# A change to a kernel

A Trainium2 kernel in raw Bass. Each change is traced through the code before it is run; then its result is given, and at the end why.

## The inputs

From the reference program:

~~~python
D_MODEL = 1024
BATCH = 1
SEQ = 512
DEPTH = 1
MIX_WIDTH = D_MODEL
CONV_WIDTH = D_MODEL // 2
CONV_GROUPS = 8
CONV_GROUP_DIM = CONV_WIDTH // CONV_GROUPS
CONV_KSIZE = 31
GMLP_WIDTH = MIX_WIDTH - CONV_WIDTH
GMLP_HEADS = 8
GMLP_HEAD_DIM = GMLP_WIDTH // GMLP_HEADS
CHUNK = 128
N_GROUPS = 4
EXPERTS_PER_GROUP = 8
N_EXPERTS = N_GROUPS * EXPERTS_PER_GROUP
TOP_K_INNER = 2
D_EXPERT = D_MODEL // 4
N_MOD = 6
EPS = 1e-6
kernel_name = "hybrid_conv_gmlp_hmoe_block"
_drawn_inputs = setup_inputs
def setup_inputs(seed: int = 0) -> dict:
    key = jax.random.key(seed)
    ks = jax.random.split(key, 24)
    f32 = jnp.float32
    L, D = DEPTH, D_MODEL
    n = lambda k, shape, s: jax.random.normal(k, shape, f32) * s
    return {
        "x": n(ks[0], (BATCH, SEQ, D), 1.0),
        "c": n(ks[1], (BATCH, D), 1.0),
        "w_ada": n(ks[2], (L, D, N_MOD * D), 0.5 * D ** -0.5),
        "b_ada": n(ks[3], (L, N_MOD * D), 0.01),
        "g_mix": 1.0 + n(ks[4], (L, D), 0.02),
        "w_in": n(ks[5], (L, D, 2 * MIX_WIDTH), D ** -0.5),
        "conv_w": n(ks[6], (L, CONV_KSIZE, CONV_WIDTH), CONV_KSIZE ** -0.5),
        "conv_b": n(ks[7], (L, CONV_WIDTH), 0.01),
        "conv_ln_g": 1.0 + n(ks[8], (L, CONV_GROUPS, CONV_GROUP_DIM), 0.02),
        "conv_ln_b": n(ks[9], (L, CONV_GROUPS, CONV_GROUP_DIM), 0.01),
        "sgu_ln_g": 1.0 + n(ks[10], (L, GMLP_HEADS, GMLP_HEAD_DIM), 0.02),
        "sgu_ln_b": n(ks[11], (L, GMLP_HEADS, GMLP_HEAD_DIM), 0.01),
        "sgu_w": n(ks[12], (L, GMLP_HEADS, CHUNK, CHUNK), CHUNK ** -0.5),
        "sgu_b": 1.0 + n(ks[13], (L, GMLP_HEADS, CHUNK), 0.1),
        "w_out": n(ks[14], (L, MIX_WIDTH, D), MIX_WIDTH ** -0.5),
        "g_ffn": 1.0 + n(ks[15], (L, D), 0.02),
        "w_coarse": n(ks[16], (L, D, N_GROUPS), D ** -0.5),
        "b_coarse": n(ks[17], (L, N_GROUPS), 0.01),
        "w_fine": n(ks[18], (L, N_GROUPS, D, EXPERTS_PER_GROUP), D ** -0.5),
        "b_fine": n(ks[19], (L, N_GROUPS, EXPERTS_PER_GROUP), 0.01),
        "w_gate": n(ks[20], (L, N_EXPERTS, D, D_EXPERT), D ** -0.5),
        "w_up": n(ks[21], (L, N_EXPERTS, D, D_EXPERT), D ** -0.5),
        "w_down": n(ks[22], (L, N_EXPERTS, D_EXPERT, D), D_EXPERT ** -0.5),
        "g_final": 1.0 + n(ks[23], (D,), 0.02),
    }
def setup_inputs(seed=0):
    import zlib
    import numpy as np
    out = dict(_drawn_inputs(seed))
    spreads = {}
    factors = {'b_ada': 4.465,
     'g_mix': 7.957,
     'conv_b': 8.0,
     'conv_ln_g': 8.0,
     'conv_ln_b': 64.0,
     'sgu_ln_g': 8.0,
     'sgu_ln_b': 8.0,
     'sgu_b': 3.194,
     'g_ffn': 5.961,
     'b_coarse': 8.0,
     'b_fine': 8.0,
     'g_final': 8.541}
    for name, (base, spread) in spreads.items():
        noise = np.random.default_rng([zlib.crc32(name.encode()), seed]).standard_normal(out[name].shape)
        drawn = base * np.exp(spread * noise) if base else spread * noise
        out[name] = __import__('jax').numpy.asarray(drawn.astype(out[name].dtype))
    for name, factor in factors.items():
        out[name] = (out[name] * factor).astype(out[name].dtype)
    return out
~~~

## The kernel

This version passes the check below. Parts that the changes do not touch are left out, as marked.

~~~python
from contextlib import ExitStack, contextmanager
import concourse.bass as bass
from concourse import mybir
P = 128
F32 = mybir.dt.float32
F16 = mybir.dt.float16
I32 = mybir.dt.int32
U32 = mybir.dt.uint32
ALU = mybir.AluOpType
ACT = mybir.ActivationFunctionType
AX_X = mybir.AxisListType.X
def build_block(nc, x, c, w_ada, b_ada, g_mix, w_in, conv_w, conv_b, conv_ln_g, conv_ln_b,
                sgu_ln_g, sgu_ln_b, sgu_w, sgu_b, w_out, g_ffn, w_coarse, b_coarse,
                w_fine, b_fine, w_gate, w_up, w_down, g_final, out):
    S, D = x.shape[1], x.shape[2]
    KC = D // P
    T = S // P
    CW = conv_w.shape[2]
    CT = CW // P
    TAPS = conv_w.shape[1]
    PAD = TAPS - 1
    HEADS = sgu_w.shape[1]
    HD = CW // HEADS
    G = w_coarse.shape[2]
    EG = w_fine.shape[3]
    NE = G * EG
    DE = w_gate.shape[3]
    FC = DE // P
    NV = TAPS + 5 + 2
    HALF = D // 2
    SLOTS = 64
    NR = G + NE
    EPS = 1e-6
    RING = 6
    N_CONST = 6
    SLOT_W = 2 * KC * DE + FC * D
    GU_W = 2 * KC * DE
    ADA_BUFS = 5
    ROUND = 4 * HALF
    ROUNDS = w_ada.shape[2] // ROUND
    AHEAD = 4
    OOB = 2 * S * 2
    XG = 4
    YB = 3
    ROWS = 12
    assert (S, D, CW, HD, NE, DE, OOB) == (512, 1024, 512, 64, 32, 256, 2048)
    xn_rows = nc.dram_tensor("xn_rows", [S, D], F32).ap()
    y_rows = nc.dram_tensor("y_rows", [2 * 2 * S, HALF], F32).ap()
    with ExitStack() as ctx:
        def sb(name, shape, dt=F32):
            return ctx.enter_context(nc.sbuf_tensor(name, shape, dt))
        def sem(name):
            return ctx.enter_context(nc.semaphore(name))
        ps = ctx.enter_context(nc.psum_tensor("ps", [P, 8, HALF], F32))
        ring = sb("ring", [P, RING * SLOT_W])
        work = sb("work", [P, 12288])
        x_sb = sb("x_sb", [P, T, D])
        mod2 = sb("mod2", [P, HALF])
        ident = sb("ident", [P, P])
        ones = sb("ones", [P, P])
        group_mean = sb("group_mean", [P, P])
        slot_iota = sb("slot_iota", [P, P])
        before16 = sb("before16", [P, P], F16)
        ones16 = sb("ones16", [P, P], F16)
        w_router = sb("w_router", [P, KC, NR])
        conv_c = sb("conv_c", [P, CT, NV])
        b_router = sb("b_router", [P, NR])
        c_col = sb("c_col", [P, KC])
        logits = sb("logits", [P, T, NR])
        gffn_col = sb("gffn_col", [P, KC])
# ... lines 71 to 77 left out
        stat = sb("stat", [P, 8, T])
        def ring_at(off, n):
            return ring[:, off:off + n]
        def ada_buf(b):
            return ring_at(b * ROUND, ROUND)
# ... lines 83 to 88 left out
        h_t = ring_at(o + 8192, KC * S).rearrange("p (k n) -> p k n", k=KC)
# ... lines 90 to 104 left out
        xn = work[:, 0:4096].rearrange("p (t n) -> p t n", t=T)
        sig = work[:, 4096:5120].rearrange("p (b n) -> p b n", b=2)
        w_sgu_raw = work[:, 5120:6144].rearrange("p (h n) -> p h n", h=HEADS)
        conv_raw = work[0:NV, 6144:6656]
        fine_raw = work[:, 6656:6912].rearrange("p (g k e) -> p g k e", g=G, k=KC)
        coarse_raw = work[:, 6912:6944].rearrange("p (k g) -> p k g", k=KC)
# ... lines 111 to 114 left out
        def rt(n, dt=F32):
            a = work[:, o[0]:o[0] + n]
            o[0] += n
            return a if dt == F32 else a.bitcast(dt)
# ... lines 119 to 157 left out
        acc = ring_at(T * 2 * D, T * D).rearrange("p (t n) -> p t n", t=T)
        gfin = ring_at(T * 3 * D, D)
# ... lines 160 to 162 left out
        consts_in = sem("consts_in")
# ... lines 164 to 179 left out
        xn_ready = sem("xn_ready")
        conv_c_turned = sem("conv_c_turned")
        conv_c_ready = sem("conv_c_ready")
        xn_turned = sem("xn_turned")
        xnt_ready_dve = sem("xnt_ready_dve")
        xnt_ready_act = sem("xnt_ready_act")
# ... lines 186 to 191 left out
        h_dve = sem("h_dve")
# ... lines 193 to 248 left out
        down_done = sem("down_done")
        y_ready = sem("y_ready")
        scattered = [sem(f"scattered{b}") for b in range(YB)]
        ov_place = sem("ov_place")
        ov_free = sem("ov_free")
# ... lines 254 to 269 left out
        tokens_here = sem("tokens_here")
        all_scattered = sem("all_scattered")
        gfin_in = sem("gfin_in")
        gt2_spread = sem("gt2_spread")
        gt2_ready = sem("gt2_ready")
        y_in = [sem(f"y_in{t}") for t in range(T)]
        x3_ready = sem("x3_ready")
        x3_squared = sem("x3_squared")
        x3_root = sem("x3_root")
        x3_rstd = sem("x3_rstd")
        x3_normed = sem("x3_normed")
        out_ready = sem("out_ready")
        out_stored = sem("out_stored")
        x_rows = x.rearrange("b (t p) d -> (b t) p d", p=P)
        out_rows = out.rearrange("b (t p) d -> (b t) p d", p=P)
        ada_v = w_ada.rearrange("l (p k) n -> (l p) k n", k=KC)
        win_dram = w_in.rearrange("l (k p) n -> (l p) k n", k=KC)
        wout_dram = w_out.rearrange("l (m p) n -> (l p) m n", p=P)
        gate_dram = w_gate.rearrange("l e (p k) f -> (l e) p (k f)", k=KC)
        up_dram = w_up.rearrange("l e (p k) f -> (l e) p (k f)", k=KC)
        down_dram = w_down.rearrange("l e (c p) n -> (l e) p c n", p=P)
        def col_of(v):
            return v.rearrange("l (p k) -> (l p) k", k=KC)
        def load_gate_up(eng, e, slot, done):
            base = ring[:, slot * SLOT_W:(slot + 1) * SLOT_W]
            eng.dma_start(base[:, 0:GU_W // 2], gate_dram[e]).then_inc(done, 16)
            eng.dma_start(base[:, GU_W // 2:GU_W], up_dram[e]).then_inc(done, 16)
        def load_down(eng, e, slot, done):
            base = ring[:, slot * SLOT_W:(slot + 1) * SLOT_W]
            eng.dma_start(base[:, GU_W:SLOT_W].rearrange("p (c n) -> p c n", c=FC),
                          down_dram[e]).then_inc(done, 16)
        def load_expert(eng, e, slot, done):
            load_gate_up(eng, e, slot, done)
            load_down(eng, e, slot, done)
        block = ctx.enter_context(nc.Block())
        @contextmanager
        def extra_blocks(eng, e):
            blocks = eng.value_load(block_info[0:1, 0, bass.ds(e, 1)], min_val=0, max_val=S // SLOTS)
            with eng.If(blocks > 1):
                before = eng.value_load(block_info[0:1, 1, bass.ds(e, 1)], min_val=0, max_val=2 * S // SLOTS)
                with eng.Fori(1, blocks) as j:
                    yield before + j - 1
        @block.sync
        def _(sp):
            for t in range(T):
                sp.dma_start(x_sb[:, t, :], x_rows[t]).then_inc(x_in[t], 16)
            def ada_unit(n):
                b = n % ADA_BUFS
                if n >= ADA_BUFS:
                    sp.wait_ge(ada_used, n - ADA_BUFS + 1)
                r, k = n // KC, n % KC
                sp.dma_start(ada_buf(b), ada_v[:, k, r * ROUND:(r + 1) * ROUND]).then_inc(ada_in[b], 16)
            for n in range(KC):
                ada_unit(n)
            for q, dst, first in ((0, win_a, 0), (1, win_g, CW), (3, win_v, 3 * CW), (2, win_u, 2 * CW)):
                sp.dma_start(dst, win_dram[:, :, first:first + CW]).then_inc(win_in[q], 16)
            for n in range(KC, ROUNDS * KC):
                ada_unit(n)
# ... lines 328 to 352 left out
            load_expert(sp, 5, 5, expert_in[5])
            def reload(e, slot, old):
                sp.wait_ge(gate_up_done, old + 1)
                sp.wait_ge(step_passed, old + 1)
                load_gate_up(sp, e, slot, expert_in[slot])
                sp.wait_ge(down_done, old + 1)
                load_down(sp, e, slot, expert_in[slot])
            with sp.Fori(0, (NE - RING) // RING) as i:
                for r in range(RING):
                    reload(RING + RING * i + r, r, RING * i + r)
            for e in range(NE - NE % RING, NE):
                reload(e, e % RING, e - RING)
            sp.wait_ge(all_scattered, 1)
            back = y_rows.rearrange("(h k t p) n -> t k p h n", h=2, k=2, p=P)
            for t in range(T):
                for k in range(2):
                    sp.dma_start(y_back[:, t, k], back[t, k]).then_inc(y_in[t], 16)
            sp.dma_start(gfin, g_final.rearrange("(o d) -> o d", o=1).to_broadcast([P, D])
                         ).then_inc(gfin_in, 16)
            for t in range(T):
                sp.wait_ge(out_ready, t + 1)
                sp.dma_start(out_rows[t], acc[:, t, :]).then_inc(out_stored, 16)
            sp.wait_ge(out_stored, 16 * T)
        @block.gpsimd
        def _(pool):
            done = [0]
            def link(ins):
                ins.then_inc(pool_order, 1)
                done[0] += 1
                pool.wait_ge(pool_order, done[0])
            link(pool.memset(eps_col[:], EPS))
            link(pool.memset(ident[:], 1.0))
            pool.affine_select(out=ident[:], in_=ident[:], compare_op=ALU.is_equal, fill=0.0, base=0,
                               pattern=[[1, P]], channel_multiplier=-1).then_inc(norm_ready, 1)
            pool.memset(bada_sb, 0.0).then_inc(bada_zero, 1)
# ... lines 388 to 409 left out
            pool.memset(y_pad[:, :, 0:PAD], 0.0).then_inc(pool_consts, 1)
            pool.wait_ge(consts_in, 16 * N_CONST)
            link(pool.tensor_copy(w_router[:, :, 0:G], coarse_raw))
            for g in range(G):
# ... lines 414 to 422 left out
            link(pool.memset(xg_x, 0.0))
            def gather(e, b, r, wait_buffer):
                pool.wait_ge(rows_ready, e + 1)
                if wait_buffer:
                    pool.wait_ge(xg_turned, e - XG + 1)
                pool.sem_inc(pool_go, 1)
                pool.indirect_dma_start(
                    xg[0:SLOTS, b].rearrange("p k n -> p (k n)"), None, xn_rows,
                    bass.IndirectOffsetOnAxis(row_idx[0:SLOTS, r, 0:1], 0),
                    bounds_check=S - 1, oob_is_err=False).then_inc(gathered[b], 16)
            def scatter(e, b, r):
                pool.wait_ge(y_ready, e + 1)
                pool.sem_inc(pool_go, 1)
                pool.indirect_dma_start(
                    y_rows, bass.IndirectOffsetOnAxis(row_idx[:, r, 1:2], 0), y_exp[:, b], None,
                    bounds_check=4 * S - 1, oob_is_err=False).then_inc(scattered[b], 16)
            for b in range(2):
                pool.wait_ge(xn2_stored[b], 16 * T // 2)
            for e in range(AHEAD + 1):
                gather(e, e % XG, e % ROWS, e >= XG)
            pool.sem_inc(ov_free, 1)
            pool.wait_ge(routed, 1)
            def extra(e):
                with extra_blocks(pool, e) as n:
                    pool.wait_ge(ov_rows, n + 1)
                    pool.sem_inc(pool_go, 1)
                    pool.indirect_dma_start(
                        xg_x[0:SLOTS].rearrange("p k n -> p (k n)"), None, xn_rows,
                        bass.IndirectOffsetOnAxis(row_idx_x[0:SLOTS, 0:1], 0),
                        bounds_check=S - 1, oob_is_err=False).then_inc(ov_gathered, 16)
                    pool.wait_ge(ov_y, n + 1)
                    pool.sem_inc(pool_go, 1)
                    pool.indirect_dma_start(
                        y_rows, bass.IndirectOffsetOnAxis(row_idx_x[:, 1:2], 0), y_exp_x, None,
                        bounds_check=4 * S - 1, oob_is_err=False).then_inc(ov_scattered, 16)
                    pool.wait_ge(ov_scattered, 16 * n + 16)
                    pool.sem_inc(ov_free, 1)
            for e in range(2):
                if e:
                    gather(e + AHEAD, (e + AHEAD) % XG, (e + AHEAD) % ROWS, e + AHEAD >= XG)
                extra(e)
                scatter(e, e % YB, e % ROWS)
            with pool.Fori(0, 2) as i:
                for r in range(ROWS):
                    e = 2 + ROWS * i + r
                    gather(e + AHEAD, (2 + r + AHEAD) % XG, (2 + r + AHEAD) % ROWS, True)
                    extra(e)
                    scatter(e, (2 + r) % YB, (2 + r) % ROWS)
            for e in range(2 + 2 * ROWS, NE):
                if e + AHEAD < NE:
                    gather(e + AHEAD, (e + AHEAD) % XG, (e + AHEAD) % ROWS, True)
                extra(e)
                scatter(e, e % YB, e % ROWS)
            for b in range(YB):
                pool.wait_ge(scattered[b], 16 * len(range(b, NE, YB)))
            pool.sem_inc(all_scattered, 1)
        @block.scalar
        def _(act):
            done = [0]
            def link(ins):
                ins.then_inc(act_order, 1)
                done[0] += 1
                act.wait_ge(act_order, done[0])
            act.dma_start(c_col[:], col_of(c)).then_inc(c_in, 16)
            flat = "l g d -> l (g d)"
            for row, src in (
                (0, conv_w[0]), (TAPS, conv_b), (TAPS + 1, conv_ln_g.rearrange(flat)),
                (TAPS + 2, conv_ln_b.rearrange(flat)), (TAPS + 3, sgu_ln_g.rearrange(flat)),
                (TAPS + 4, sgu_ln_b.rearrange(flat)), (TAPS + 5, g_mix.rearrange("l (h n) -> (l h) n", h=2)),
            ):
                act.dma_start(conv_raw[row:row + src.shape[0]], src).then_inc(rows_in, 16)
            for dst, src in (
                (w_sgu_raw, sgu_w[0].rearrange("h t s -> t h s")),
                (gffn_col[:], col_of(g_ffn)),
                (coarse_raw, w_coarse[0].rearrange("(p k) g -> p k g", k=KC)),
                (fine_raw, w_fine[0].rearrange("g (p k) e -> p g k e", k=KC)),
                (b_router[:, 0:G], b_coarse.to_broadcast([P, G])),
                (b_router[:, G:NR], b_fine.rearrange("l g e -> l (g e)").to_broadcast([P, NE])),
            ):
                act.dma_start(dst, src).then_inc(consts_in, 16)
            act.wait_ge(c_in, 16)
            act.activation(c_col[:], c_col[:], ACT.Silu).then_inc(c_act_ready, 1)
            act.wait_ge(norm_ready, 1)
            for t in range(T):
                act.wait_ge(x_in[t], 16)
                link(act.activation(xn[:, t, :], x_sb[:, t, :], ACT.Square, accum_out=stat[:, 0, t:t + 1]))
                act.activation(stat[:, 1, t:t + 1], stat[:, 0, t:t + 1], ACT.Sqrt, bias=eps_col[:],
                               scale=1.0 / D).then_inc(x_root, 1)
            act.wait_ge(xn_turned, 1)
            for k in range(1, KC, 2):
                act.copy(h_t[:, k, :], ps[:, k, :]).then_inc(xnt_ready_act, 1)
            def mod_cols(r, rows, pairs):
                act.wait_ge(mod_rows_ready, r + 1)
                for q, v in pairs:
                    part = slice((q % 2) * P // 2, (q % 2) * P // 2 + P // 2)
                    act.dma_start(mod_col[part, v, :], rows[32 * q:32 * q + 1, :].rearrange(
                        "o (p k) -> o p k", k=KC)).then_inc(mod_cols_in[r - 1], 16)
            act.wait_ge(a1_ready, 1)
            act.wait_ge(xnt_ready_act, KC // 2)
            for k in range(1, KC, 2):
                act.activation(h_t[:, k, :], h_t[:, k, :], ACT.Identity, bias=mod1_nat[:, 0, k:k + 1],
                               scale=a1_col[:, k:k + 1]).then_inc(h_act, 1)
            for i in range(CT):
                act.wait_ge(z_done, 2 * i + 2)
                if i >= 2:
                    act.wait_ge(glu_ready, i - 1)
                act.activation(sig[:, i % 2, :], ps[:, (2 * i + 1) % 4, :], ACT.Sigmoid).then_inc(sig_ready, 1)
            def ln_square(n):
                act.wait_ge(ln_centred, n + 1)
                if n >= 1:
                    act.wait_ge(ln_var, n)
                act.activation(ln_sq, ln_yc[:, n % 2, :], ACT.Square).then_inc(ln_squared, 1)
            def ln_sqrt(n):
                act.wait_ge(ln_var, n + 1)
                if n >= 1:
                    act.wait_ge(ln_normed, n)
                act.activation(ln_root, ps[:, 6, :], ACT.Sqrt, bias=eps_col[:]).then_inc(ln_rooted, 1)
            def v_scale(n):
                act.wait_ge(ln_normed, n + 1)
                act.activation(v_t[:, n, :], v_t[:, n, :], ACT.Identity, bias=conv_c[:, n, TAPS + 4:TAPS + 5],
                               scale=conv_c[:, n, TAPS + 3:TAPS + 4]).then_inc(v_scaled, 1)
            def v_out(n):
                act.wait_ge(v_turned, n + 1)
                act.copy(v_sb[:, :, n * P:(n + 1) * P], ps[:, 7, :].rearrange("p (t n) -> p t n", t=T)
                         ).then_inc(v_ready, 1)
            for n in range(2 * CT, 4 * CT):
                act.wait_ge(z_done, n + 1)
                dst = v_t[:, n - 2 * CT, :] if n < 3 * CT else y_cat[:, n - 2 * CT, :]
                act.activation(dst, ps[:, n % 4, :], ACT.Gelu_apprx_tanh).then_inc(gelu_ready, 1)
                if n == 2 * CT:
                    mod_cols(1, mod01[:, 1], [(q, 0) for q in (2, 3)])
# ... lines 554 to 559 left out
                if 9 <= n < 11:
                    act.wait_ge(gt1_spread, n - 8)
                    act.copy(gt1b[:, (n - 9) * HALF:(n - 8) * HALF], ps[:, 7, :]).then_inc(gt1_ready, 1)
                if 11 <= n < 15:
                    v_out(n - 11)
# ... lines 565 to 570 left out
            for i in range(CT):
                act.wait_ge(ln_normed, CT + i + 1)
                act.activation(y_cat[:, i, :], y_cat[:, i, :], ACT.Silu, bias=conv_c[:, i, TAPS + 2:TAPS + 3],
                               scale=conv_c[:, i, TAPS + 1:TAPS + 2]).then_inc(conv_out, 1)
            def norm2(t):
                row = xn2[:, t % 2].rearrange("p k n -> p (k n)")
                act.wait_ge(x2_ready, 2 * t + 2)
                if t >= 2:
                    act.wait_ge(xn2_stored[t % 2], 16)
                    act.wait_ge(xn2_turned, t - 1)
                link(act.activation(row, x_sb[:, t, :], ACT.Square, accum_out=stat[:, 2, t:t + 1]))
                act.activation(stat[:, 3, t:t + 1], stat[:, 2, t:t + 1], ACT.Sqrt, bias=eps_col[:],
                               scale=1.0 / D).then_inc(x2_root, 1)
                act.wait_ge(xn2_ready, t + 1)
                act.dma_start(xn_rows[t * P:(t + 1) * P, :], row).then_inc(xn2_stored[t % 2], 16)
            def h2_out(t):
                act.wait_ge(xn2_turned, t + 1)
                act.wait_ge(a2_ready, 1)
                for k in range(KC // 2, KC):
                    act.activation(y_cat[:, k, t * P:(t + 1) * P], ps[:, 4 + k // 4, (k % 4) * P:(k % 4 + 1) * P],
                                   ACT.Identity, bias=mod_col[:, 0, k:k + 1], scale=a2_col[:, k:k + 1]
                                   ).then_inc(h2_act, 1)
# ... lines 593 to 606 left out
            act.wait_ge(gt2_spread, 1)
            act.copy(gt2_exp, ps[:, 0, :]).then_inc(gt2_ready, 1)
            def turn_out(dst, bank, used, at, got):
                act.wait_ge(used, at)
                for k in range(KC):
                    last = act.activation(dst[:, k, :], ps[:, bank, k * SLOTS:(k + 1) * SLOTS], ACT.Identity,
                                          bias=mod_col[:, 0, k:k + 1], scale=a2_col[:, k:k + 1])
                last.then_inc(got, 1)
            def silu(dst, bank, used, at, got):
                act.wait_ge(used, at)
                act.activation(dst, ps[:, bank, 0:P], ACT.Silu).then_inc(got, 1)
            def expert_step(e, b2, first, last):
                if not last:
                    if not first:
                        act.wait_ge(gate_up_done, e)
                    turn_out(xt[:, 1 - b2], 1 - b2, xg_turned, e + 2, xt_ready)
                if not first:
                    act.wait_ge(hid_ready, e)
                silu(gate_act[:, b2, :], 2 + b2, gate_up_done, e + 1, silu_ready)
                with extra_blocks(act, e) as n:
                    turn_out(xt_x, b2, ov_turned, n + 1, ov_xt)
                    silu(gate_act_x, 3 - b2, ov_gate_up, n + 1, ov_silu)
            turn_out(xt[:, 0], 0, xg_turned, 1, xt_ready)
            act.wait_ge(routed, 1)
            expert_step(0, 0, True, False)
            with act.Fori(0, 5) as i:
                for r in range(RING):
                    expert_step(1 + RING * i + r, (1 + r) % 2, False, False)
            expert_step(NE - 1, (NE - 1) % 2, False, True)
            for t in range(T):
                act.wait_ge(x3_ready, 2 * t + 2)
                link(act.activation(acc[:, t, :], x_sb[:, t, :], ACT.Square, accum_out=stat[:, 4, t:t + 1]))
                act.activation(stat[:, 5, t:t + 1], stat[:, 4, t:t + 1], ACT.Sqrt, bias=eps_col[:],
                               scale=1.0 / D).then_inc(x3_root, 1)
                act.wait_ge(x3_rstd, t + 1)
                act.activation(acc[:, t, :], x_sb[:, t, :], ACT.Copy, scale=stat[:, 6, t:t + 1]
                               ).then_inc(x3_normed, 1)
        @block.vector
        def _(dve):
            done = [0]
            def link(ins):
                ins.then_inc(dve_order, 1)
                done[0] += 1
                dve.wait_ge(dve_order, done[0])
            dve.wait_ge(c_act_ready, 1)
            dve.tensor_copy(c_rep, c_col[:].unsqueeze(2).to_broadcast([P, KC, 32])).then_inc(c_rep_ready, 1)
            for t in range(T):
                dve.wait_ge(x_root, t + 1)
                link(dve.reciprocal(stat[:, 6, t:t + 1], stat[:, 1, t:t + 1]))
                dve.tensor_scalar(xn[:, t, :], x_sb[:, t, :], stat[:, 6, t:t + 1], None, ALU.mult
                                  ).then_inc(xn_ready, 1)
            dve.wait_ge(xn_turned, 1)
            for k in range(0, KC, 2):
                dve.tensor_copy(h_t[:, k, :], ps[:, k, :]).then_inc(xnt_ready_dve, 1)
            def mod_rows(r, rows, bank):
                dve.wait_ge(ada_used, KC * (r + 1))
                dve.tensor_tensor(rows, ps[:, bank, :], bada_sb[:, r, :], ALU.add).then_inc(mod_rows_ready, 1)
            dve.wait_ge(bada_in, 64)
            mod_rows(0, mod01[:, 0], 4)
            dve.wait_ge(conv_c_turned, 1)
            dve.tensor_copy(conv_c[:], ps[:, 7, 0:CT * NV].rearrange("p (i n) -> p i n", i=CT)
                            ).then_inc(conv_c_ready, 1)
            dve.wait_ge(mod0_turned, 1)
            dve.tensor_copy(mod1_nat[:].rearrange("p v (h j) -> p (v h) j", h=2),
                            ps[:, 5, :].rearrange("p (j q m) -> p q j m", j=4, q=4)[:, :, :, 0]
                            ).then_inc(mod1_ready, 1)
            dve.wait_ge(mod1_ready, 1)
            dve.wait_ge(conv_c_ready, 1)
            dve.scalar_tensor_tensor(a1_col[:].rearrange("p (h j) -> p h j", h=2),
                                     mod1_nat[:, 1, :].rearrange("p (h j) -> p h j", h=2), 1.0,
                                     conv_c[:, :, TAPS + 5:TAPS + 7].rearrange("p j h -> p h j"),
                                     ALU.add, ALU.mult).then_inc(a1_ready, 1)
            dve.wait_ge(a1_ready, 1)
            dve.wait_ge(xnt_ready_dve, KC // 2)
            for k in range(0, KC, 2):
                dve.tensor_scalar(h_t[:, k, :], h_t[:, k, :], a1_col[:, k:k + 1], mod1_nat[:, 0, k:k + 1],
                                  ALU.mult, ALU.add).then_inc(h_dve, 1)
            dve.wait_ge(pool_consts, 1)
            def glu(i):
                dve.wait_ge(sig_ready, i + 1)
                dve.tensor_tensor(y_pad[:, i, PAD:PAD + S], ps[:, (2 * i) % 4, :], sig[:, i % 2, :], ALU.mult
                                  ).then_inc(glu_ready, 1)
            steps, tap_at = [0], {}
# ... lines 690 to 704 left out
            def ln_centre(n):
                src = v_t[:, n, :] if n < CT else y_cat[:, n - CT, :]
                dve.wait_ge(ln_mean, n + 1)
                dve.tensor_tensor(ln_yc[:, n % 2, :], src, ps[:, 5, :], ALU.subtract).then_inc(ln_centred, 1)
            def ln_norm(n):
                dst = v_t[:, n, :] if n < CT else y_cat[:, n - CT, :]
                dve.wait_ge(ln_rooted, n + 1)
                dve.reciprocal(ln_root, ln_root).then_inc(ln_rstd, 1)
                dve.wait_ge(ln_rstd, n + 1)
                dve.tensor_tensor(dst, ln_yc[:, n % 2, :], ln_root, ALU.mult).then_inc(ln_normed, 1)
            def sgu_weights(j):
                dve.wait_ge(sgu_w_turned, j + 1)
                dve.tensor_tensor(w_sgu_t[:, 4 * j:4 * j + 4, :],
                                  ps[:, 7, :].rearrange("p (h n) -> p h n", h=4),
                                  tri.unsqueeze(1).to_broadcast([P, 4, P]), ALU.mult).then_inc(sgu_w_ready, 1)
            glu(0)
            conv((0,), 0, 18)
# ... lines 722 to 761 left out
            def residual(t):
# ... lines 763 to 772 left out
                dve.tensor_scalar(xn2[:, t % 2], x_sb[:, t, :].rearrange("p (n k) -> p k n", k=KC),
                                  stat[:, 7, t:t + 1], None, ALU.mult).then_inc(xn2_ready, 1)
            def router_in(t):
                dve.wait_ge(xn2_turned, t + 1)
                dve.wait_ge(a2_ready, 1)
                for k in range(KC // 2):
                    dve.tensor_scalar(y_cat[:, k, t * P:(t + 1) * P], ps[:, 4 + k // 4, (k % 4) * P:(k % 4 + 1) * P],
                                      a2_col[:, k:k + 1], mod_col[:, 0, k:k + 1], ALU.mult, ALU.add
                                      ).then_inc(h2_dve, 1)
            def logits_out(t):
                dve.wait_ge(logits_done, t + 1)
                dve.tensor_tensor(logits[:, t, :], ps[:, 6 + t % 2, 0:NR], b_router[:], ALU.add
                                  ).then_inc(logits_ready, 1)
# ... lines 786 to 802 left out
            link(last)
            dve.tensor_scalar(neg_max, top_c[:, :, 0], -1.0, None, ALU.mult).then_inc(neg_max_ready, 1)
            for t in range(T):
                last = dve.max_index(top_ci[:, t, :], top_c[:, t, :], coarse8[:, t, :])
# ... lines 807 to 842 left out
            iota_b = slot_iota[:].unsqueeze(1).to_broadcast([P, T, P])
            def pick(e, dst, got):
                dve.tensor_tensor(dst, iota_b, place[:, :, bass.ds(e, 1)].to_broadcast([P, T, P]),
                                  ALU.is_equal).then_inc(got, 1)
            def rows(dst, used, at, got):
                dve.wait_ge(used, at)
                dve.tensor_tensor(dst, ps[:, 7, 0:2], row_off[:], ALU.add).then_inc(got, 1)
            def hidden(dst, act_in, bank, used, at, got):
                dve.wait_ge(used, at)
                dve.tensor_tensor(dst, act_in, ps[:, bank, P:2 * P], ALU.mult).then_inc(got, 1)
            def hidden_t(dst, used, at, got):
                dve.wait_ge(used, at)
                dve.tensor_copy(dst, ps[:, 4, 0:P]).then_inc(got, 1)
            def y_out(dst, bank, used, at, got):
                dve.wait_ge(used, at)
                dve.tensor_tensor(dst, ps[:, bank, :], gt2_exp, ALU.mult).then_inc(got, 1)
            def step(e, b2, r, yb, first, pick_next, rows_next, scat):
                if pick_next:
                    dve.wait_ge(rows_found, e + AHEAD)
                    pick(e + AHEAD + 1, picks[:, 1 - b2], picks_ready)
                if rows_next:
# ... lines 864 to 901 left out
            link(dve.reciprocal(grp, grp))
            link(dve.tensor_tensor(gate_k[:, 0, :], grp, p_grp, ALU.mult))
            link(dve.tensor_tensor(gate_k[:, 1, :], gate_k[:, 0, :], e_diff, ALU.mult))
            dve.wait_ge(routed, 1)
            dve.wait_ge(gt2_ready, 1)
            for e in range(YB + 1):
                step(e, e % 2, (e + AHEAD) % ROWS, (e - 1) % YB, max(3 - e, 0), True, True, None)
            with dve.Fori(0, 2) as i:
                for r in range(ROWS):
                    step(YB + 1 + ROWS * i + r, (YB + 1 + r) % 2, (YB + 1 + r + AHEAD) % ROWS, r % YB, 0, True, True,
                         (scattered[r % YB], 16 * (ROWS // YB * i + r // YB + 1)))
            for e in range(YB + 1 + 2 * ROWS, NE):
                step(e, e % 2, (e + AHEAD) % ROWS, (e - 1) % YB, 0, False, False,
                     (scattered[(e - 1) % YB], 16 * ((e - 1) // YB)))
            dve.wait_ge(scattered[(NE - 1) % YB], 16 * ((NE - 1) // YB))
            y_out(y_exp[:, (NE - 1) % YB], 6, down_done, NE, y_ready)
            def gated(t):
                for k in range(2):
                    dve.wait_ge(y_in[t], 32)
                    if k:
                        dve.wait_ge(x3_ready, 2 * t + 1)
                    dve.scalar_tensor_tensor(x_sb[:, t, :], y_back[:, t, k].rearrange("p h n -> p (h n)"),
                                             gate_k[:, k, t:t + 1], x_sb[:, t, :], ALU.mult, ALU.add
                                             ).then_inc(x3_ready, 1)
            def rstd3(t):
                dve.wait_ge(x3_root, t + 1)
                dve.reciprocal(stat[:, 6, t:t + 1], stat[:, 5, t:t + 1]).then_inc(x3_rstd, 1)
            def final(t):
                dve.wait_ge(x3_normed, t + 1)
                dve.wait_ge(gfin_in, 16)
                dve.tensor_tensor(acc[:, t, :], acc[:, t, :], gfin, ALU.mult).then_inc(out_ready, 1)
            gated(0)
            for t in range(T):
                if t + 1 < T:
                    gated(t + 1)
                rstd3(t)
                if t >= 1:
                    final(t - 1)
            final(T - 1)
        @block.tensor
        def _(pe):
            pe.wait_ge(norm_ready, 1)
            for t in range(T):
                pe.wait_ge(xn_ready, t + 1)
                for k in range(KC):
                    last = pe.transpose(ps[:, k, t * P:(t + 1) * P],
                                        xn[:, t, k * P:(k + 1) * P], ident[:])
            last.then_inc(xn_turned, 1)
            def ada(n, bank):
                r, k = n // KC, n % KC
                pe.wait_ge(ada_in[n % ADA_BUFS], 16 * (n // ADA_BUFS + 1))
                for q in range(4):
                    last = pe.matmul(ps[32 * q:32 * q + 32, bank, :], c_rep[:, k, :],
                                     ada_buf(n % ADA_BUFS)[:, q * HALF:(q + 1) * HALF],
                                     start=(k == 0), stop=(k == KC - 1))
                last.then_inc(ada_used, 1)
            pe.wait_ge(c_rep_ready, 1)
            pe.wait_ge(xnt_ready_dve, 3)
            for n in range(KC):
                ada(n, 4)
            pe.wait_ge(rows_in, 16 * 7)
            pe.wait_ge(xnt_ready_act, KC // 2)
            for i in range(CT):
                last = pe.transpose(ps[:, 7, i * NV:(i + 1) * NV], conv_raw[:, i * P:(i + 1) * P],
                                    ident[0:NV, 0:NV])
            last.then_inc(conv_c_turned, 1)
            pe.wait_ge(mod_rows_ready, 1)
            for j in range(4):
                last = pe.transpose(ps[:, 5, j * P:(j + 1) * P], mod01[:, 0, j * P:(j + 1) * P], ident[:])
            last.then_inc(mod0_turned, 1)
            def z_tile(n):
                bank = n % 4
                if n >= 4:
                    if n < 2 * CT + 4:
                        old = n - 4
                        if old < 2 * CT:
                            pe.wait_ge(sig_ready if old % 2 else glu_ready, old // 2 + 1)
                    if n - 4 >= 2 * CT:
                        pe.wait_ge(gelu_ready, n - 4 - 2 * CT + 1)
                if n < 2 * CT:
                    q, w, cols = n % 2, (win_a, win_g)[n % 2], n // 2
                elif n < 3 * CT:
                    q, w, cols = 3, win_v, n - 2 * CT
                else:
                    q, w, cols = 2, win_u, n - 3 * CT
                pe.wait_ge(win_in[q], 16)
                for k in range(KC):
                    if n == 0:
                        pe.wait_ge(h_act if k % 2 else h_dve, k // 2 + 1)
                    last = pe.matmul(ps[:, bank, :], w[:, k, cols * P:(cols + 1) * P], h_t[:, k, :],
                                     start=(k == 0), stop=(k == KC - 1))
                last.then_inc(z_done, 1)
            def ln_mean_of(n):
                if n < CT:
                    pe.wait_ge(gelu_ready, n + 1)
                else:
                    pe.wait_ge(conv_step, TAPS * CT if n >= CT + 2 else TAPS * 2)
                if n >= 1:
                    pe.wait_ge(ln_centred, n)
                src = v_t[:, n, :] if n < CT else y_cat[:, n - CT, :]
                pe.matmul(ps[:, 5, :], group_mean[:], src, start=True, stop=True).then_inc(ln_mean, 1)
            def ln_var_of(n):
                pe.wait_ge(ln_squared, n + 1)
                if n >= 1:
                    pe.wait_ge(ln_rooted, n)
                pe.matmul(ps[:, 6, :], group_mean[:], ln_sq, start=True, stop=True).then_inc(ln_var, 1)
            def turn_v(n):
                pe.wait_ge(v_scaled, n + 1)
                if n >= 1:
                    pe.wait_ge(v_ready, n)
                else:
                    pe.wait_ge(gt1_ready, 2)
                for t in range(T):
                    last = pe.transpose(ps[:, 7, t * P:(t + 1) * P], v_t[:, n, t * P:(t + 1) * P], ident[:])
                last.then_inc(v_turned, 1)
            for n in range(4 * CT):
# ... lines 1018 to 1028 left out
                if 7 <= n < 9:
                    if n == 7:
                        pe.wait_ge(consts_in, 16 * N_CONST)
                        pe.wait_ge(pool_consts, 1)
                        pe.wait_ge(conv_c_ready, 1)
# ... lines 1034 to 1063 left out
            def mix(t, h, half):
                bank = 2 * (t % 2) + h
                for m in range(half * CT, (half + 1) * CT):
                    last = pe.matmul(ps[:, bank, :], y_cat[:, m, t * P:(t + 1) * P],
                                     wout_sb[:, m, h * HALF:(h + 1) * HALF], start=(m == CT), stop=(m == CT - 1))
                if half == 0:
                    last.then_inc(mix_done, 1)
            def turn_xn2(t):
                pe.wait_ge(xn2_ready, t + 1)
                if t >= 1:
                    pe.wait_ge(h2_act, KC // 2 * t)
                    pe.wait_ge(h2_dve, KC // 2 * t)
                for k in range(KC):
                    last = pe.transpose(ps[:, 4 + k // 4, (k % 4) * P:(k % 4 + 1) * P], xn2[:, t % 2, k, :], ident[:])
                last.then_inc(xn2_turned, 1)
            def route(t):
                if t >= 2:
                    pe.wait_ge(logits_ready, t - 1)
                pe.wait_ge(h2_act, KC // 2 * (t + 1))
                pe.wait_ge(h2_dve, KC // 2 * (t + 1))
                for k in range(KC):
                    last = pe.matmul(ps[:, 6 + t % 2, 0:NR], y_cat[:, k, t * P:(t + 1) * P],
                                     w_router[:, k, :], start=(k == 0), stop=(k == KC - 1), skip_group_check=True)
                last.then_inc(logits_done, 1)
            def mix_all(t, h):
                pe.wait_ge(x2_ready, 2 * (t - 2) + h + 1)
                mix(t, h, 1)
                mix(t, h, 0)
# ... lines 1092 to 1121 left out
            def count(tiles, lhs, t):
                n = tiles.stop - tiles.start
                return pe.matmul(ps[:, 7, tiles.start * NE:tiles.stop * NE], lhs,
                                 hot16[:, t, :].unsqueeze(1).to_broadcast([P, n, NE]), start=False,
                                 stop=(t == T - 1), skip_group_check=True)
# ... lines 1127 to 1132 left out
            last.then_inc(counted, 1)
            def find_rows(e, src, got):
                for t in range(T):
                    last = pe.matmul(ps[:, 7, 0:2], src[:, t, :],
                                     row_vals[:, t, bass.ds(e, 1), :].rearrange("p o v -> p (o v)"),
                                     start=(t == 0), stop=(t == T - 1), skip_group_check=True)
                last.then_inc(got, 1)
            def turn(src, bank, got):
                pe.sem_inc(tokens_here, 1)
                for k in range(KC):
                    last = pe.transpose(ps[:, bank, k * SLOTS:(k + 1) * SLOTS], src[0:SLOTS, k, :],
                                        ident[0:SLOTS, 0:SLOTS])
                last.then_inc(got, 1)
            def gate_up(src, bank, slot, got):
                w = ring[:, slot * SLOT_W:slot * SLOT_W + GU_W].rearrange("p (g k f) -> p g k f", g=2, k=KC)
                for k in range(KC):
                    for j in range(2):
                        last = pe.matmul(ps[SLOTS * j:SLOTS * (j + 1), bank, 0:2 * P].rearrange(
                            "p (g f) -> p g f", g=2), src[:, k, :], w[:, :, k, j * P:(j + 1) * P],
                            start=(k == 0), stop=(k == KC - 1), skip_group_check=True)
                last.then_inc(got, 1)
            def turn_hidden(src, got):
                pe.transpose(ps[:, 4, 0:P], src, ident[:]).then_inc(got, 1)
            def down(src, bank, slot, got):
                w = ring[:, slot * SLOT_W + GU_W:(slot + 1) * SLOT_W].rearrange("p (c n) -> p c n", c=FC)
                for f in range(FC):
                    for j in range(2):
                        last = pe.matmul(ps[SLOTS * j:SLOTS * (j + 1), bank, :], src[:, f * SLOTS:(f + 1) * SLOTS],
                                         w[:, f, j * HALF:(j + 1) * HALF], start=(f == 0), stop=(f == FC - 1),
                                         skip_group_check=True)
                last.then_inc(got, 1)
            def step(e, b2, slot, bg, tokens, weights, first, y_free, find, nxt):
                if find:
                    pe.wait_ge(picks_ready, e + AHEAD + 1)
                    pe.wait_ge(rows_ready, e + AHEAD)
                    find_rows(e + AHEAD, picks[:, b2], rows_found)
                if nxt:
# ... lines 1170 to 1185 left out
                with extra_blocks(pe, e) as n:
                    pe.wait_ge(hid_t_ready, e + 1)
                    if find:
                        pe.wait_ge(rows_ready, e + AHEAD + 1)
                    if y_free or b2 == 0 and not first:
                        pe.wait_ge(y_ready, e - 1)
# ... lines 1192 to 1227 left out
_INS = ["x", "c", "w_ada", "b_ada", "g_mix", "w_in", "conv_w", "conv_b", "conv_ln_g", "conv_ln_b",
        "sgu_ln_g", "sgu_ln_b", "sgu_w", "sgu_b", "w_out", "g_ffn", "w_coarse", "b_coarse",
        "w_fine", "b_fine", "w_gate", "w_up", "w_down", "g_final"]
def kernel(**inputs):
# ... lines 1232 to 1237 left out
    for name in _INS:
        a = _np.ascontiguousarray(inputs[name])
        arrays[f"in_{name}"] = a
        args.append(nc.dram_tensor(f"in_{name}", a.shape, _mybir.dt.from_np(a.dtype), kind="ExternalInput").ap())
    shape = inputs["x"].shape
    out = nc.dram_tensor("out", shape, _mybir.dt.float32, kind="ExternalOutput").ap()
# ... lines 1244 to 1247 left out
~~~

## The check

Each version is built for the chip and then run in the instruction-level simulator with its race detector on. The run must end, and the outputs must be finite and agree with the reference within bounds. A version can fail by a data race, a semaphore race, a deadlock, NaN or inf, wrong values, a read of memory that it has not written, or a refusal by the build. The simulator fills memory that was never written with NaN and refuses most reads of bytes that still belong to an earlier tile. The race detector takes semaphore waits and drains, with what follows from them, as order. Queue order serves between TensorE's matmuls and transposes, except in the row-tile case below; on another engine it does not order a compute instruction's write after an earlier compute instruction's read, whatever the distance. It also counts as data races, when nothing orders them, two engines on one PSUM bank and 32-partition quadrant, reads included; two matmuls from different row tiles of one tiling mode into one bank and quadrant; and two Pool instructions in which different Q7 cores both read or both write the same 16 partitions, the cores being counted from each operand's start partition. A wait on an engine's compute instruction covers its earlier compute instructions. Most reads of SBUF or PSUM bytes last written under another tensor's name are refused, padding included.

## Change 1, to the kernel above

~~~diff
--- before.py
+++ after.py
@@ -32,6 +32,7 @@
     NR = G + NE
     EPS = 1e-6
     RING = 6
+    XN_BANK = (0, 1, 2, 3, 5, 6, 7, 0)
     N_CONST = 6
     SLOT_W = 2 * KC * DE + FC * D
     GU_W = 2 * KC * DE
@@ -279,6 +280,7 @@
         x3_rstd = sem("x3_rstd")
         x3_normed = sem("x3_normed")
         out_ready = sem("out_ready")
+        last_out_ready = sem("last_out_ready")
         out_stored = sem("out_stored")
         x_rows = x.rearrange("b (t p) d -> (b t) p d", p=P)
         out_rows = out.rearrange("b (t p) d -> (b t) p d", p=P)
@@ -362,15 +364,19 @@
                     reload(RING + RING * i + r, r, RING * i + r)
             for e in range(NE - NE % RING, NE):
                 reload(e, e % RING, e - RING)
+            sp.wait_ge(down_done, NE - NE % RING - RING + 3)
+            sp.dma_start(gfin, g_final.rearrange("(o d) -> o d", o=1).to_broadcast([P, D])
+                         ).then_inc(gfin_in, 16)
             sp.wait_ge(all_scattered, 1)
             back = y_rows.rearrange("(h k t p) n -> t k p h n", h=2, k=2, p=P)
             for t in range(T):
                 for k in range(2):
                     sp.dma_start(y_back[:, t, k], back[t, k]).then_inc(y_in[t], 16)
-            sp.dma_start(gfin, g_final.rearrange("(o d) -> o d", o=1).to_broadcast([P, D])
-                         ).then_inc(gfin_in, 16)
-            for t in range(T):
-                sp.wait_ge(out_ready, t + 1)
+            for t in range(T):
+                if t < 2:
+                    sp.wait_ge(out_ready, t + 1)
+                else:
+                    sp.wait_ge(last_out_ready, t - 1)
                 sp.dma_start(out_rows[t], acc[:, t, :]).then_inc(out_stored, 16)
             sp.wait_ge(out_stored, 16 * T)
         @block.gpsimd
@@ -457,25 +463,30 @@
                         bounds_check=4 * S - 1, oob_is_err=False).then_inc(ov_scattered, 16)
                     pool.wait_ge(ov_scattered, 16 * n + 16)
                     pool.sem_inc(ov_free, 1)
-            for e in range(2):
+            for e in range(3):
                 if e:
-                    gather(e + AHEAD, (e + AHEAD) % XG, (e + AHEAD) % ROWS, e + AHEAD >= XG)
+                    gather(e + AHEAD, (e + AHEAD) % XG, (e + AHEAD) % ROWS, True)
+                    scatter(e - 1, (e - 1) % YB, (e - 1) % ROWS)
                 extra(e)
-                scatter(e, e % YB, e % ROWS)
             with pool.Fori(0, 2) as i:
                 for r in range(ROWS):
-                    e = 2 + ROWS * i + r
-                    gather(e + AHEAD, (2 + r + AHEAD) % XG, (2 + r + AHEAD) % ROWS, True)
+                    e = 3 + ROWS * i + r
+                    gather(e + AHEAD, (3 + r + AHEAD) % XG, (3 + r + AHEAD) % ROWS, True)
+                    scatter(e - 1, (2 + r) % YB, (2 + r) % ROWS)
                     extra(e)
-                    scatter(e, (2 + r) % YB, (2 + r) % ROWS)
-            for e in range(2 + 2 * ROWS, NE):
+            for e in range(3 + 2 * ROWS, NE):
                 if e + AHEAD < NE:
                     gather(e + AHEAD, (e + AHEAD) % XG, (e + AHEAD) % ROWS, True)
+                scatter(e - 1, (e - 1) % YB, (e - 1) % ROWS)
                 extra(e)
-                scatter(e, e % YB, e % ROWS)
+            scatter(NE - 1, (NE - 1) % YB, (NE - 1) % ROWS)
             for b in range(YB):
                 pool.wait_ge(scattered[b], 16 * len(range(b, NE, YB)))
             pool.sem_inc(all_scattered, 1)
+            pool.wait_ge(gfin_in, 16)
+            for t in range(2):
+                pool.wait_ge(x3_normed, t + 1)
+                pool.tensor_tensor(acc[:, t, :], acc[:, t, :], gfin, ALU.mult).then_inc(out_ready, 1)
         @block.scalar
         def _(act):
             done = [0]
@@ -491,15 +502,6 @@
                 (TAPS + 4, sgu_ln_b.rearrange(flat)), (TAPS + 5, g_mix.rearrange("l (h n) -> (l h) n", h=2)),
             ):
                 act.dma_start(conv_raw[row:row + src.shape[0]], src).then_inc(rows_in, 16)
-            for dst, src in (
-                (w_sgu_raw, sgu_w[0].rearrange("h t s -> t h s")),
-                (gffn_col[:], col_of(g_ffn)),
-                (coarse_raw, w_coarse[0].rearrange("(p k) g -> p k g", k=KC)),
-                (fine_raw, w_fine[0].rearrange("g (p k) e -> p g k e", k=KC)),
-                (b_router[:, 0:G], b_coarse.to_broadcast([P, G])),
-                (b_router[:, G:NR], b_fine.rearrange("l g e -> l (g e)").to_broadcast([P, NE])),
-            ):
-                act.dma_start(dst, src).then_inc(consts_in, 16)
             act.wait_ge(c_in, 16)
             act.activation(c_col[:], c_col[:], ACT.Silu).then_inc(c_act_ready, 1)
             act.wait_ge(norm_ready, 1)
@@ -510,7 +512,9 @@
                                scale=1.0 / D).then_inc(x_root, 1)
             act.wait_ge(xn_turned, 1)
             for k in range(1, KC, 2):
-                act.copy(h_t[:, k, :], ps[:, k, :]).then_inc(xnt_ready_act, 1)
+                if k == KC - 1:
+                    act.wait_ge(xn_turned, 2)
+                act.copy(h_t[:, k, :], ps[:, XN_BANK[k], :]).then_inc(xnt_ready_act, 1)
             def mod_cols(r, rows, pairs):
                 act.wait_ge(mod_rows_ready, r + 1)
                 for q, v in pairs:
@@ -522,6 +526,15 @@
             for k in range(1, KC, 2):
                 act.activation(h_t[:, k, :], h_t[:, k, :], ACT.Identity, bias=mod1_nat[:, 0, k:k + 1],
                                scale=a1_col[:, k:k + 1]).then_inc(h_act, 1)
+            for dst, src in (
+                (w_sgu_raw, sgu_w[0].rearrange("h t s -> t h s")),
+                (gffn_col[:], col_of(g_ffn)),
+                (coarse_raw, w_coarse[0].rearrange("(p k) g -> p k g", k=KC)),
+                (fine_raw, w_fine[0].rearrange("g (p k) e -> p g k e", k=KC)),
+                (b_router[:, 0:G], b_coarse.to_broadcast([P, G])),
+                (b_router[:, G:NR], b_fine.rearrange("l g e -> l (g e)").to_broadcast([P, NE])),
+            ):
+                act.dma_start(dst, src).then_inc(consts_in, 16)
             for i in range(CT):
                 act.wait_ge(z_done, 2 * i + 2)
                 if i >= 2:
@@ -638,9 +651,10 @@
                 link(act.activation(acc[:, t, :], x_sb[:, t, :], ACT.Square, accum_out=stat[:, 4, t:t + 1]))
                 act.activation(stat[:, 5, t:t + 1], stat[:, 4, t:t + 1], ACT.Sqrt, bias=eps_col[:],
                                scale=1.0 / D).then_inc(x3_root, 1)
-                act.wait_ge(x3_rstd, t + 1)
-                act.activation(acc[:, t, :], x_sb[:, t, :], ACT.Copy, scale=stat[:, 6, t:t + 1]
-                               ).then_inc(x3_normed, 1)
+                if t < 2:
+                    act.wait_ge(x3_rstd, t + 1)
+                    act.activation(acc[:, t, :], x_sb[:, t, :], ACT.Copy, scale=stat[:, 6, t:t + 1]
+                                   ).then_inc(x3_normed, 1)
         @block.vector
         def _(dve):
             done = [0]
@@ -657,11 +671,12 @@
                                   ).then_inc(xn_ready, 1)
             dve.wait_ge(xn_turned, 1)
             for k in range(0, KC, 2):
-                dve.tensor_copy(h_t[:, k, :], ps[:, k, :]).then_inc(xnt_ready_dve, 1)
+                dve.tensor_copy(h_t[:, k, :], ps[:, XN_BANK[k], :]).then_inc(xnt_ready_dve, 1)
             def mod_rows(r, rows, bank):
                 dve.wait_ge(ada_used, KC * (r + 1))
                 dve.tensor_tensor(rows, ps[:, bank, :], bada_sb[:, r, :], ALU.add).then_inc(mod_rows_ready, 1)
             dve.wait_ge(bada_in, 64)
+            dve.wait_ge(xn_turned, 2)
             mod_rows(0, mod01[:, 0], 4)
             dve.wait_ge(conv_c_turned, 1)
             dve.tensor_copy(conv_c[:], ps[:, 7, 0:CT * NV].rearrange("p (i n) -> p i n", i=CT)
@@ -926,27 +941,19 @@
             def rstd3(t):
                 dve.wait_ge(x3_root, t + 1)
                 dve.reciprocal(stat[:, 6, t:t + 1], stat[:, 5, t:t + 1]).then_inc(x3_rstd, 1)
-            def final(t):
-                dve.wait_ge(x3_normed, t + 1)
-                dve.wait_ge(gfin_in, 16)
-                dve.tensor_tensor(acc[:, t, :], acc[:, t, :], gfin, ALU.mult).then_inc(out_ready, 1)
             gated(0)
             for t in range(T):
                 if t + 1 < T:
                     gated(t + 1)
                 rstd3(t)
-                if t >= 1:
-                    final(t - 1)
-            final(T - 1)
+                if t >= 2:
+                    dve.wait_ge(x3_rstd, t + 1)
+                    dve.wait_ge(gfin_in, 16)
+                    dve.scalar_tensor_tensor(acc[:, t, :], x_sb[:, t, :], stat[:, 6, t:t + 1], gfin,
+                                             ALU.mult, ALU.mult).then_inc(last_out_ready, 1)
         @block.tensor
         def _(pe):
             pe.wait_ge(norm_ready, 1)
-            for t in range(T):
-                pe.wait_ge(xn_ready, t + 1)
-                for k in range(KC):
-                    last = pe.transpose(ps[:, k, t * P:(t + 1) * P],
-                                        xn[:, t, k * P:(k + 1) * P], ident[:])
-            last.then_inc(xn_turned, 1)
             def ada(n, bank):
                 r, k = n // KC, n % KC
                 pe.wait_ge(ada_in[n % ADA_BUFS], 16 * (n // ADA_BUFS + 1))
@@ -956,10 +963,20 @@
                                      start=(k == 0), stop=(k == KC - 1))
                 last.then_inc(ada_used, 1)
             pe.wait_ge(c_rep_ready, 1)
-            pe.wait_ge(xnt_ready_dve, 3)
-            for n in range(KC):
+            for t in range(T):
+                ada(t, 4)
+                pe.wait_ge(xn_ready, t + 1)
+                for k in range(KC - 1):
+                    last = pe.transpose(ps[:, XN_BANK[k], t * P:(t + 1) * P], xn[:, t, k * P:(k + 1) * P], ident[:])
+            last.then_inc(xn_turned, 1)
+            pe.wait_ge(xnt_ready_dve, 1)
+            for t in range(T):
+                last = pe.transpose(ps[:, XN_BANK[KC - 1], t * P:(t + 1) * P], xn[:, t, D - P:D], ident[:])
+            last.then_inc(xn_turned, 1)
+            for n in range(T, KC):
                 ada(n, 4)
             pe.wait_ge(rows_in, 16 * 7)
+            pe.wait_ge(xnt_ready_dve, KC // 2)
             pe.wait_ge(xnt_ready_act, KC // 2)
             for i in range(CT):
                 last = pe.transpose(ps[:, 7, i * NV:(i + 1) * NV], conv_raw[:, i * P:(i + 1) * P],
~~~

### Trace

1. The hunks in order.
 - `XN_BANK = (0, 1, 2, 3, 5, 6, 7, 0)`: PSUM banks for the eight xn columns; bank 4 is left out.
 - New semaphore `last_out_ready`.
 - SP: the `gfin` load moves before the `all_scattered` wait, behind `down_done`; the store waits split over two semaphores.
 - Pool: three peeled trips, scatter moved one trip later and placed behind the gather, two `tensor_tensor` at the end.
 - ACT: six `consts_in` DMAs move behind the `h_act` loop; the k=7 copy waits `xn_turned` 2; the final Copy runs only for t<2.
 - DVE: copies use `XN_BANK`; a wait on `xn_turned` 2 before `mod_rows`; a fused `scalar_tensor_tensor` for t≥2.
 - PE: `ada(0..3)` interleaved with transposes; k=7 transposed later into bank 0; an extra wait on `xnt_ready_dve`.

2. `gfin` bytes. `SLOT_W` = 2·8·256 + 2·1024 = 6144. `gfin` starts at ring element T·3·D = 12288, so it fills 12288 to 13312, the head of slot 2, in the gate weights. Slot 2 holds experts 2, 8, 14, 20, 26; experts 30 and 31 go to slots 0 and 1. The wait value is 32 − 2 − 6 + 3 = 27, so `down(26)` has finished. `gate_up(26)` must be earlier on PE, since `down(26)` consumes what it yields.

3. Does an overflow block of expert 26 read slot 2 after `down(26)`? `reload` also waits `step_passed`; this load does not. The end of PE's `step` is left out. The printed part has `extra_blocks(pe, e)` begin with `pe.wait_ge(hid_t_ready, e + 1)`, which `down(e)` would already need; it would be redundant if `down(e)` came first. The wait `pe.wait_ge(y_ready, e - 1)` frees a bank last used by expert e−2, the one with e's parity, which also fits the extras running before `down(e)`. `reload` itself lets `step_passed` precede `down_done`. PE matmuls complete in program order (the Trainium skill, TensorE page), so in that order 27 covers the extras. The placement remains inferred, not printed.

4. Can that wait block SP? `reload(31, 1, 25)` already waits `down_done` 26. PE's step 27 needs only loads issued earlier. It is then followed by `all_scattered`, as before. No cycle.

5. Pool trip counts. Prologue gathers are 0..4. Trips e=1,2 gather 5, 6; the Fori has e=3..26 and gathers 7..30; e=27 gathers 31 and 28..31 gather none. Scatters: e=1,2 give 0,1; the Fori gives 2..25; 27..31 give 26..30; the last line gives 31. Each is done once. Indices: (3+r+4)%4, (2+r)%3 and %12 all survive 12·i, as 12 divides by 4, 3 and 12.

6. Does the swap deadlock? Old order was scatter(e−1), gather(e+4), extra(e); the new one is gather(e+4), scatter(e−1), extra(e). Only that pair trades places. gather(e+4) waits `rows_ready` e+5 and `xg_turned` e+1. DVE's step e, with row slot `(e + AHEAD) % ROWS`, makes row e+4. Its printed scatter wait is `16 * ((e - 1) // YB)` on buffer (e−1)%3: at e=4 that is 16 on buffer 0, scatter 0, issued in Pool trip 1. At e=15 it is 64 on buffer 2, scatters 2, 5, 8, 11; scatter 11 goes out in Pool trip 12. At e=31 it is 160 on buffer 0, ending at scatter 27, issued in trip 28. All lie ahead of the trip whose gather needs step e, so nothing waits on scatter(e−1) early. extra(e) still follows scatter(e−1), as in the old order.

7. Row slot reuse: row e+4 overwrites row e−8. Step e−1's y_out waited for scatter e−5 in the same buffer as e−8, so that read is over. Gather e−8 was turned long before. For y_exp, a buffer is refilled only after its previous scatter completes, hence no two scatters of one semaphore overlap.

8. Tail on Pool. `acc[:, t, :]` is written by ACT Square, then Copy with `x3_normed`; Pool waits t+1 and `gfin_in` 16 (one DMA). SBUF fp32 `tensor_tensor` is legal on Pool, and all operands start at partition 0, so every core keeps its own 16 partitions. The two instructions touch separate acc slices. SP waits `out_ready` 1 and 2; both increments come from Pool in order.

9. Tail on DVE, t=2 and 3. `stat[:, 6]` comes from `rstd3` and is guarded by `dve.wait_ge(x3_rstd, t + 1)`. x_sb was written by DVE's `gated`; ACT waited `x3_ready` 2t+2 before Square, and `x3_root` t+1 comes back, so that read-after-write is ordered. The same `x3_root` puts ACT's Square write of acc before DVE's write. `last_out_ready` reaches 1, 2; SP waits t−1 = 1, 2. ACT's loop for t≥2 needs no `x3_rstd`. In t=0, DVE runs `gated(1)` and `rstd3(0)` before anything waits on ACT's trip 1. No cycle.

10. The consts DMAs now follow `a1_ready`. That chain needs `ada_used` 8, `bada_in` 64, `conv_c_turned`, `mod0_turned`. Pool's `consts_in` wait stands after `norm_ready`, `bada_zero` and the y_pad memset; the lines issuing the bada loads are left out, so their place relative to it is unseen, though ACT's printed prefix does not issue them. PE's consts wait comes at n=7, past `mod0_turned`. Readers keep the same semaphore and target 96 = 16·6. No earlier tenant could own those destinations, as the old DMAs started without a wait.

11. PE front. `ada(t, 4)` accumulates in bank 4 while the transposes go to banks 0-3, 5-7: disjoint. `ada_in` buffers 0..3 are filled by SP after the x loads, needing nothing from PE; units 5..7 wait `ada_used` 1..3. `c_rep_ready` rests on c alone. Completion in program order makes `xn_turned` 1 cover k=0..6 of all t.

12. Bank 0 reuse. DVE's first copy (k=0, bank 0) increments `xnt_ready_dve` to 1; PE waits for it, then writes k=7 over bank 0 and reaches `xn_turned` 2; ACT copies k=1, 3, 5 from banks 1, 3, 6 and waits 2 before bank 0. DVE meanwhile reads 2, 5, 7. Then conv_c goes to bank 7 (DVE k=6) and mod0 to bank 5 (DVE k=4), both after `xnt_ready_dve` 4; z_tile banks 0..3 come after `xnt_ready_act` 4. No conflict.

13. Does anything overwrite xn while k=7 is unread? `mod_rows` waits `xn_turned` 2, and `ada_used` 8 too. SP's win loads follow `ada_used` 3, which formerly implied that all xn transposes were over and now does not. The win destinations are in left-out lines, as are Pool's waits before the y_pad memset. No printed line shows either touching work 0:4096.

14. Weighing: counts, banks and waits agree throughout. The riskiest new access is the early `gfin` load into slot 2, closed by `sp.wait_ge(down_done, NE - NE % RING - RING + 3)` as far as the extras precede `down`. The unseen destinations of step 13 leave some doubt, mainly of a data race. The forecast is a pass.

Verdict before the run: it passes the check (chance of passing: 77 in 100).

### Result

The version passed the check.

## Why change 1 passed

A near version failed with a data race:

~~~text
PsumBankConflict: PSUM bank conflict (core 0): PE WRITE(ps) and the earlier Activation READ(ps) both use PSUM bank 0, partitions 0-31, and nothing orders them: the earlier instruction is Activation instruction #27 and engine PE is only synchronized with Activation instructions through #23.
Prior Instruction I-1764 : ACT TensorCopy wait:S[xn_turned]>=2 out=[dt.float32@ring_set+24064:[[36864, 128], [1, 512]]] in=[dt.float32@ps_set:[[4096, 128], [1, 512]]]  update:S[xnt_ready_act]++1
[cut]
~~~

From that version to this one (the hunks that bear on the fault; 7 others are left out):

~~~diff
--- before.py
+++ after.py
@@ -976,4 +978,5 @@
             pe.wait_ge(rows_in, 16 * 7)
             pe.wait_ge(xnt_ready_dve, KC // 2)
+            pe.wait_ge(xnt_ready_act, KC // 2)
             for i in range(CT):
                 last = pe.transpose(ps[:, 7, i * NV:(i + 1) * NV], conv_raw[:, i * P:(i + 1) * P],
~~~

The easiest break is PSUM bank 0, which `XN_BANK = (0, 1, 2, 3, 5, 6, 7, 0)` uses twice. DVE's first copy empties k=0, PE writes k=7 there after `pe.wait_ge(xnt_ready_dve, 1)`, and ACT copies it out after `act.wait_ge(xn_turned, 2)`. PE next writes bank 0 in `z_tile(0)`.

That tile's first matmul waits only `win_in` and `h_dve` 1. DVE's `h_dve` increments need `a1_ready` and `xnt_ready_dve`, neither of which, without PE's wait on `xnt_ready_act`, waits for ACT's k=7 copy; the `h_act` wait comes only at k=1. So `pe.wait_ge(xnt_ready_act, KC // 2)`, ahead of the conv transposes, is the line that orders ACT's read before PE's write.

The near version lacks exactly that line. Its message names a PE write and ACT instruction #27, a copy waiting `xn_turned` ≥ 2, on bank 0, with PE synchronized only through #23. The message is cut before the PE instruction, so `z_tile(0)` is the likely writer. The rule is in the check and the message: two engines on one bank and quadrant need an order, reads included. The PSUM page of the Trainium skill states the same hazard. The passing kernel before the change has the same wait, and there DVE, not ACT, read bank 0.

On a chip. No chip run of this version is shown, and a pass in the simulator leaves that open.

The trace in hindsight. Step 12 decided it: it follows bank 0 through both uses and closes z_tile's banks with `xnt_ready_act` 4, the line the near version lacks. Step 14 ranks the `gfin` load as riskiest instead of bank 0; the near run points to bank 0.

Steps 3, 10 and 13 rest partly on left-out lines. The pass settles step 13's doubt for the simulator: no unordered overwrite of xn was reported. It also clears step 10's placement of the DMAs there. Step 3's order of an overflow block of expert 26 against `down(26)` stays open if that expert had only one block in the run, which is not printed.

To carry over. When a remap makes one PSUM bank serve two tiles, find the next PE write to that bank and check that PE's waits, or what follows from them, cover the last reader; a wait on the other evacuating engine does not cover it unless that engine was itself ordered after that reader.
